# A change to a kernel

A Trainium2 kernel in raw Bass. Each change is traced through the code before it is run; then its result is given, and at the end why.

## The inputs

From the reference program:

~~~python
D_MODEL = 1024
BATCH = 1
SEQ = 1024
DEPTH = 1
DEC_BATCH = 8
DEC_SEQ = 1
PAST_LEN = 2048
PAGE_SIZE = 128
HEAD_DIM = 64
MIX_WIDTH = D_MODEL
N_HEADS_A = MIX_WIDTH // 2 // HEAD_DIM
N_HEADS_B = MIX_WIDTH // 2 // HEAD_DIM
N_KV_B = N_HEADS_B // 4
GQA_GROUP = N_HEADS_B // N_KV_B
A_PATTERNS = ((128, 1), (512, 4), (2048, 16))
A_WINDOW_MAX = 2048
B_WINDOW = 128
BLK = 128
D_FF = 2816
NUM_BUCKETS = 32
MAX_DISTANCE = 2048
N_HEADS_TOTAL = N_HEADS_A + N_HEADS_B
ALPHA = (2 * DEPTH) ** 0.25
BETA = (8 * DEPTH) ** -0.25
LN_EPS = 1e-5
NEG = -1e30
SCALE = HEAD_DIM ** -0.5
PROJ_COLS = 3 * N_HEADS_A * HEAD_DIM + N_HEADS_B * HEAD_DIM + 2 * N_KV_B * HEAD_DIM
kernel_name = "hymba_dilated_swa_sink_macaron_deepnorm_step"
~~~

The reference program's inputs, by name, type and shape:

~~~text
x_prompt: float32 [1, 1024, 1024]
x_sample: float32 [8, 1, 1024]
cache_a_k: float32 [1, 8, 2048, 8, 64]
cache_a_v: float32 [1, 8, 2048, 8, 64]
cache_b_k: float32 [1, 8, 128, 2, 64]
cache_b_v: float32 [1, 8, 128, 2, 64]
c_prompt: float32 [1, 1024]
c_sample: float32 [8, 1024]
rel_bias: float32 [32, 16]
w_ada: float32 [1, 1024, 9216]
b_ada: float32 [1, 9216]
ffn1_wg: float32 [1, 1024, 2816]
ffn1_wu: float32 [1, 1024, 2816]
ffn1_wd: float32 [1, 2816, 1024]
w_in: float32 [1, 1024, 2304]
w_out: float32 [1, 1024, 1024]
sinks: float32 [1, 8]
ffn2_wg: float32 [1, 1024, 2816]
ffn2_wu: float32 [1, 1024, 2816]
ffn2_wd: float32 [1, 2816, 1024]
ln_g: float32 [1, 3, 1024]
ln_b: float32 [1, 3, 1024]
~~~

## The kernel

This version passes the check below. Parts that the changes do not touch are left out, as marked.

~~~python
import math
from contextlib import ExitStack
import numpy as np
import concourse.bass as bass
from concourse import mybir
P = 128
D = 1024
KT = D // P
TP = 1024
NS = 8
T = TP + NS
TB = TP // P
NG = 3
# ... lines 14 to 16 left out
FT = FF // P
CH = FT // 2
HD = 64
NH = 8
PT = 18
TQA, TKA, TVA, TQB, TKB, TVB = 0, 4, 8, 12, 16, 17
MODS = 9
MT = MODS * KT
NC1 = 1 + NS
# ... lines 26 to 36 left out
        self.nc, self.base = nc, (nc.sbuf_base + 31) // 32 * 32
    def at(self, name, shape, dtype, offset):
        size = 4 * int(np.prod(shape[1:]))
        assert offset % 32 == 0 and self.base + offset + size <= self.nc.sbuf_usable_end, (name, offset, size)
        return self.nc.alloc_sbuf_tensor_at(name, shape, dtype, offset=self.base + offset)
# ... lines 42 to 60 left out
EXT = 3 * P
EXTA = TP + P
# ... lines 63 to 65 left out
    for kind, step in enumerate(STEPS_OF):
# ... lines 67 to 85 left out
def build(nc, io):
    ctx = ExitStack()
    with ctx:
        arena = Arena(nc)
        def sem(name):
            return ctx.enter_context(nc.semaphore(name))
        def dram(name, shape):
            return nc.dram_tensor(name, shape, F32, kind="Internal").ap()
        off = 0
        Y = arena.at("Y", [P, KT, T], F32, off); off += 4 * KT * T
        HOFF = off
# ... lines 97 to 101 left out
        def weight_slot(o):
            s = len(Whi)
            Whi.append(arena.at(f"Whi{s}", [P, KT, P], F32R, o))
            Wlo.append(arena.at(f"Wlo{s}", [P, KT, P], F32R, o + wbytes))
            return o + 2 * wbytes
        off = weight_slot(weight_slot(off))
        RAW = []
        for i in range(3):
            RAW.append(arena.at(f"RAW{i}", [P, KT, P], F32, off)); off += wbytes
        ident = arena.at("ident", [P, P], F32, off); off += 4 * P
        meanw = arena.at("meanw", [P, P], F32, off); off += 4 * P
        modT = arena.at("modT", [P, MT, NC1], F32, off); off += 4 * MT * NC1
# ... lines 114 to 121 stand in the diff
        yS = arena.at("yS", [P, KT, NS], F32, off); off += 4 * KT * NS
        yv = arena.at("yv", [P, 2, KT], F32, off); off += 4 * 2 * KT
        epst = arena.at("epst", [P, 8], F32, off); off += 32
        off = up32(off)
        BIG = off
        projT = arena.at("projT", [P, PT, T], F32, BIG)
        PROJ_END = BIG + up32(4 * PT * T)
        SIL, GF = [], []
        for i in range(2):
            SIL.append(arena.at(f"SIL{i}", [P, TG], F32, off)); off += up32(4 * TG)
# ... lines 132 to 137 stand in the diff
        for s in range(4):
            off = weight_slot(off)
        LNOFF = off
# ... lines 141 to 147 stand in the diff
            NT.append(arena.at(f"NT{i}", [P, KT, TG], F32, o)); o += 4 * KT * TG
        RSTD = []
        for g in range(NG):
            RSTD.append(arena.at(f"RSTD{g}", [P, TG], F32, o)); o += up32(4 * TG)
        SQ = arena.at("SQ", [P, KT, T], F32, HOFF + 4 * KT * T)
        XTOK = arena.at("XTOK", [P, TB, D], F32, HOFF)
# ... lines 154 to 159 stand in the diff
        bank = [psum[:, i, :] for i in range(8)]
        MISC = 7
        def group(g):
            return slice(g * TG, (g + 1) * TG)
        def mm3(pe, out, whi, wlo, xhi, xlo, first, last):
# ... lines 165 to 174 stand in the diff
        class Stream:
            def __init__(self, name):
                self.hi, self.ready = sem(name + "_w_hi"), sem(name + "_w_ready")
        class FFN:
            def __init__(self, n):
                self.n = n
                self.w = Stream(f"ffn{n}")
                self.up_done, self.down_done = sem(f"ffn{n}_up_done"), sem(f"ffn{n}_down_done")
                self.silu_done, self.gf_done = sem(f"ffn{n}_silu_done"), sem(f"ffn{n}_gf_done")
                self.g_hi, self.g_ready = sem(f"ffn{n}_g_hi"), sem(f"ffn{n}_g_ready")
                self.y_evac = sem(f"ffn{n}_y_evac")
# ... lines 186 to 194 left out
        ffn = {1: FFN(1), 2: FFN(2)}
# ... lines 196 to 204 left out
        ORDER = ["ffn1", "proj", "wout", "ffn2"]
        proj_done, proj_evac = sem("proj_done"), sem("proj_evac")
        wout_done, wout_evac = sem("wout_done"), sem("wout_evac")
        ln_mean, ln_centered, ln_squared, ln_var = (sem(x) for x in ("ln_mean", "ln_centered", "ln_squared", "ln_var"))
        ln_std, ln_rstd, ln_scaled, ln_hi = (sem(x) for x in ("ln_std", "ln_rstd", "ln_scaled", "ln_hi"))
        ln_lo, ln_y, ln_small = (sem(x) for x in ("ln_lo", "ln_y", "ln_small"))
        resid_done = sem("resid_done")
        class Norm:
            def __init__(self, i):
                self.i, self.norm, self.mod = i, i > 0, i < 3
            def at(self, g):
                return NG * self.i + g + 1
            def n_at(self, g):
                return NG * (self.i - 1) + g + 1
            def half_at(self, g, half):
                return 2 * (NG * self.i + g) + half + 1
        init = Norm(0)
# ... lines 222 to 228 left out
        def split_hi(act, phase, slot, raw, use):
            act.wait_ge(raw_in[raw], use * RAW_STEP[phase] + RAW_STEP[phase] + RAW_BEFORE[phase][raw])
            act.activation(Whi[slot][:, :, :], RAW[raw][:, :, :], ACT.Copy).then_inc(W[phase].hi, 1)
# ... lines 232 to 235 left out
        def after_phase(sp, phase):
            i = ORDER.index(phase)
            if i:
                before = ORDER[i - 1]
                ring = 3 if before.startswith("ffn") else 2
                sp.wait_ge(W[before].ready, PIECES[before] + ring)
        def ffn_fetch_chunk(sp, x, c, slots=range(6)):
            for s in slots:
                fetch(sp, f"ffn{x.n}", x.source(2 * c, s), 6 * c + s, s % 3, 2 * c + s // 3)
# ... lines 245 to 248 left out
                eng.wait_ge(x.down_done, UNIT_D * c + UNIT_D)
        def ffn_split_hi(act, x, c, s):
            ffn_slot_free(act, x, c, s)
# ... lines 252 to 259 stand in the diff
                    if g == 0:
                        pe.wait_ge(x.w.ready, 6 * c + 3 + 2 * (j + 1))
                    if j == 0:
                        pe.wait_ge(ln_lo, INPUT[f"ffn{x.n}"].half_at(g, 1))
                    pe.wait_ge(x.gf_done, 6 * c + u + 1)
                    for bk, s in ((gate, 2 * j), (up, 2 * j + 1)):
                        for k in range(KT):
# ... lines 267 to 274 stand in the diff
                for d in range(KT):
                    v = KT * g + d
                    bk = bank[4 + v % 3]
                    pe.wait_ge(x.y_evac, UNIT_D * c + v + 1)
                    for j in range(2):
# ... lines 280 to 287 stand in the diff
        def ffn_act(act, x, c, more):
            for u in range(6):
                act.wait_ge(x.up_done, 6 * c + u + 7)
# ... lines 291 to 294 left out
                act.activation(Ghi[u // 3][:, group(u % 3)], GF[u % 2][:, :], ACT.Copy).then_inc(x.g_hi, 1)
                if more and u == 2:
                    for s in (0, 1):
                        ffn_split_hi(act, x, c + 1, s)
# ... lines 299 to 305 stand in the diff
                dve.wait_ge(x.silu_done, 6 * c + u + 1)
# ... lines 307 to 316 stand in the diff
                    bk = bank[4 + v % 3]
                    n = TG if g < NG - 1 else PG
                    cols = slice(g * TG, g * TG + n)
                    dve.wait_ge(x.down_done, UNIT_D * c + v + UNIT_D + 1)
                    last = dve.scalar_tensor_tensor(Y[:, d, cols], bk[:, 0:n], G9[:, d, 0:1], Y[:, d, cols],
                                                    ALU.mult, ALU.add)
# ... lines 323 to 330 stand in the diff
            for u in range(6):
                j, g = u // 3, u % 3
                pool.wait_ge(x.g_hi, 6 * c + u + 1)
                pool.tensor_tensor(Glo[j][:, group(g)], GF[u % 2][:, :], Ghi[j][:, group(g)].bitcast(F32),
                                   ALU.subtract).then_inc(x.g_ready, 1)
                if more and u == 2:
                    for s in (0, 1):
                        ffn_split_lo(pool, x, c + 1, s)
# ... lines 339 to 378 stand in the diff
            o = MT + (3 * KT if what == "b" else 0) + i * KT
            return vecT[:, o:o + KT]
        prep_steps = [0]
        def prep(dve, shift, scale, norm, last_norm=False):
            def step(ins):
                prep_steps[0] += 1
                ins.then_inc(mod_prep, 1)
                dve.wait_ge(mod_prep, prep_steps[0])
            if scale is not None:
                step(dve.tensor_scalar(A9[:, :, :], mod(scale), 1.0, None, ALU.add))
            if norm is None:
                step(dve.tensor_copy(B9[:, :, :], mod(shift)))
                return
            g, b = lnv("g", norm), lnv("b", norm)
            if scale is not None:
                step(dve.tensor_tensor(B9[:, :, :], A9[:, :, :], b.unsqueeze(2).to_broadcast([P, KT, NC1]), ALU.mult))
                step(dve.tensor_tensor(B9[:, :, :], B9[:, :, :], mod(shift), ALU.add))
                step(dve.tensor_tensor(A9[:, :, :], A9[:, :, :], g.unsqueeze(2).to_broadcast([P, KT, NC1]), ALU.mult))
            a = 1.0 if last_norm else ALPHA
            step(dve.tensor_scalar(yv[:, 0, :], g, a, None, ALU.mult))
            step(dve.tensor_scalar(yv[:, 1, :], b, a, None, ALU.mult))
        def prep_gate(dve, which, factor):
            for ins in (lambda: dve.tensor_scalar(G9[:, :, :], mod(which), factor, None, ALU.mult),
                        lambda: dve.memset(yS[:, :, :], 0.0)):
                prep_steps[0] += 1
                ins().then_inc(mod_prep, 1)
                dve.wait_ge(mod_prep, prep_steps[0])
        def samples_in(dve):
            for ins in (lambda: dve.tensor_tensor(yS[:, :, :], yS[:, :, :], G9[:, :, 1:], ALU.mult),
                        lambda: dve.tensor_tensor(Y[:, :, TP:], Y[:, :, TP:], yS[:, :, :], ALU.add)):
                prep_steps[0] += 1
                ins().then_inc(mod_prep, 1)
# ... lines 411 to 415 left out
        def mean_pe(pe, n, g):
            sum_pe(pe, bank[MEAN_BANK[g]][:, 0:TG], lambda k: Y[:, k, group(g)]).then_inc(ln_mean, 1)
        def var_pe(pe, n, g):
            pe.wait_ge(ln_squared, n.n_at(g))
            sum_pe(pe, bank[VAR_BANK[g]][:, 0:TG], lambda k: SQ[:, k, group(g)]).then_inc(ln_var, 1)
# ... lines 421 to 435 left out
        def scaled(dve, n, g):
            def step(ins):
                small_steps[0] += 1
                ins.then_inc(ln_small, 1)
                dve.wait_ge(ln_small, small_steps[0])
            cols = PG if g == NG - 1 and n.mod else TG
            own = slice(g * TG, g * TG + cols)
            if n.norm:
                dve.wait_ge(ln_std, n.n_at(g))
                dve.reciprocal(RSTD[g][:, :], RSTD[g][:, :]).then_inc(ln_rstd, 1)
                dve.wait_ge(ln_rstd, n.n_at(g))
                dve.wait_ge(ln_centered, n.n_at(g))
            if n.mod and g == 2:
                dve.wait_ge(ln_lo, n.half_at(0, 1))
            if n.mod and g == NG - 1:
                ys, ts = Y[:, :, TP:], NT[g % 2][:, :, PG:]
                if n.norm:
                    step(dve.tensor_tensor(ts, ys, RSTD[g][:, PG:].unsqueeze(1).to_broadcast([P, KT, NS]), ALU.mult))
                    step(dve.tensor_tensor(ts, ts, A9[:, :, 1:], ALU.mult))
                else:
                    step(dve.tensor_tensor(ts, ys, A9[:, :, 1:], ALU.mult))
                step(dve.tensor_tensor(ts, ts, B9[:, :, 1:], ALU.add))
            if not n.norm:
                for k in range(KT):
                    last = dve.tensor_scalar(NT[g % 2][:, k, 0:cols], Y[:, k, own], A9[:, k, 0:1], B9[:, k, 0:1],
                                             ALU.mult, ALU.add)
                    if k % 4 == 3:
                        last.then_inc(ln_scaled, 1)
                return
            for k in range(KT):
                out = NT[g % 2][:, k, 0:cols] if n.mod else Y[:, k, own]
                gain = A9[:, k, 0:1] if n.mod else yv[:, 0, k:k + 1]
                last = dve.scalar_tensor_tensor(out, Y[:, k, own], gain, RSTD[g][:, 0:cols], ALU.mult, ALU.mult)
                if k % 4 == 3:
                    last.then_inc(ln_small if n.mod else ln_scaled, 1)
            if n.mod:
                for k in range(KT):
                    if k % 4 == 0:
                        small_steps[0] += 1
                        dve.wait_ge(ln_small, small_steps[0])
                    last = dve.tensor_scalar(NT[g % 2][:, k, 0:cols], NT[g % 2][:, k, 0:cols], B9[:, k, 0:1], None, ALU.add)
                    if k % 4 == 3:
                        last.then_inc(ln_scaled, 1)
# ... lines 479 to 487 left out
        def norm_y(dve, n, g):
            dve.wait_ge(ln_scaled, n.half_at(g, 1))
# ... lines 490 to 503 left out
        def square(act, n, g):
            act.wait_ge(ln_centered, n.n_at(g))
            act.activation(SQ[:, :, group(g)], Y[:, :, group(g)], ACT.Square).then_inc(ln_squared, 1)
        def std(act, n, g):
            act.wait_ge(ln_var, n.n_at(g))
            act.activation(RSTD[g][:, :], bank[VAR_BANK[g]][:, 0:TG], ACT.Sqrt, bias=epst[:, 0:1]).then_inc(ln_std, 1)
        def input_hi(act, n, g, half):
            ks = slice(4 * half, 4 * half + 4)
            act.wait_ge(ln_scaled, n.half_at(g, half))
            if n.mod:
                last = act.activation(Hhi[:, ks, group(g)], NT[g % 2][:, ks, :], ACT.Copy)
            else:
                for k in range(KT)[ks]:
                    y = Y[:, k, group(g)]
                    last = act.activation(y, y, ACT.Identity, bias=yv[:, 1, k:k + 1])
            last.then_inc(ln_hi, 1)
        def norm_act(act, n):
            if not n.norm:
# ... lines 522 to 527 stand in the diff
            std(act, n, 0)
            if n.i == 1:
# ... lines 530 to 538 left out
            if n.i == 3:
                out_half(act, 0, 1)
# ... lines 541 to 553 stand in the diff
                act.wait_ge(done, NG * (2 * i + j) - NG)
            split_hi(act, phase, j, j, i)
        def pair_pe(pe, phase, done, evac, i, h_numbers, h_sem):
            for j in range(2):
                pe.wait_ge(W[phase].ready, 2 * i + j + 3)
                for g in range(NG):
# ... lines 560 to 562 left out
                    for k in range(KT):
                        last = mm3(pe, bank[u][:, 0:TG], Whi[j][:, k, :], Wlo[j][:, k, :],
                                   Hhi[:, k, group(g)], Hlo[:, k, group(g)], k == 0, k == KT - 1)
                    last.then_inc(done, 1)
        def proj_fetch(sp, i):
            for j in range(2):
                sp.wait_ge(W["proj"].ready, 2 * i + j + 1)
                for k in (0, 4):
                    sp.dma_start(RAW[j][:, k:k + 4, :], win[:, k:k + 4, bass.ds((2 * i + j) * P, P)]).then_inc(raw_in[j], 16)
# ... lines 572 to 594 left out
        out_ready, out_pe, out_act = sem("out_ready"), sem("out_pe"), sem("out_act")
        out_slot = [sem(f"out_slot{i}") for i in range(4)]
        OUT_BANKS = ((3, 4), (0, 1))
        def wout_dve(dve, i):
            for j in range(2):
                for g in range(NG):
                    n = TG if g < NG - 1 else PG
                    d, cols = 2 * i + j, slice(g * TG, g * TG + n)
                    bk = bank[NG * j + g]
                    dve.wait_ge(wout_done, 6 * i + NG * j + g + 1)
                    last = dve.scalar_tensor_tensor(Y[:, d, cols], bk[:, 0:n], G9[:, d, 0:1], Y[:, d, cols],
                                                    ALU.mult, ALU.add)
                    if g == NG - 1:
                        last = dve.tensor_tensor(yS[:, d, :], yS[:, d, :], bk[:, PG:TG], ALU.add)
                    last.then_inc(wout_evac, 1)
        SCALE = HD ** -0.5
        bias_rows = dram("bias_rows", (P, NH * EXT))
# ... lines 612 to 622 stand in the diff
        VT = arena.at("VT", [P, TB, 10, HD], F32, o); o += 4 * TB * 10 * HD
        BIASA = arena.at("BIASA", [P, NH, TP], F32, o); o += 4 * NH * TP
# ... lines 625 to 628 left out
        assert o <= HOFF + 8 * KT * T
        o = MODROWOFF
# ... lines 631 to 646 left out
        kv_turned, kv_evac = sem("kv_turned"), sem("kv_evac")
        k_stored = [sem(f"k_stored{i}") for i in range(4)]
        v_stored = sem("v_stored")
        bb_in, ba_in, nsink_set = sem("bb_in"), sem("ba_in"), sem("nsink_set")
        s_done, s_read, exp_done = sem("s_done"), sem("s_read"), sem("exp_done")
        sink_sum, sink_exp, den_sum, rden_done, normed = (sem(x) for x in (
            "sink_sum", "sink_exp", "den_sum", "rden_done", "normed"))
        t_done, pv_done, o_evac_b, o_evac_a = sem("t_done"), sem("pv_done"), sem("o_evac_b"), sem("o_evac_a")
        t_evac = [sem("t_evac_act"), sem("t_evac_dve")]
        mix_split_hi, mix_split = sem("mix_split_hi"), sem("mix_split")
# ... lines 657 to 672 left out
        def scores_pe(pe, u, st):
# ... lines 674 to 688 left out
            else:
                t, first = u // TB - 1, 512 * st
# ... lines 691 to 696 left out
        def scores_dve(dve, u, st):
# ... lines 698 to 712 left out
            for e in range(2):
# ... lines 714 to 721 left out
                else:
                    first = 512 * st
# ... lines 724 to 730 left out
            if is_b(u) and st == 1:
                dve.wait_ge(s_read, 2 * m + 2)
                dve.tensor_tensor(U_SINK[:, u % 3, :], U_NEG[:, u % 3, :], sinkb[:, :], ALU.add).then_inc(sink_sum, 1)
# ... lines 734 to 752 left out
        def recip_dve(dve, u):
# ... lines 754 to 757 left out
            if is_b(u):
                dve.wait_ge(sink_exp, u + 1)
                dve.tensor_tensor(U_DEN[:, u % 3, :], U_DEN[:, u % 3, :], U_SINK[:, u % 3, :], ALU.add).then_inc(den_sum, 1)
# ... lines 761 to 911 left out
        def kv_sp(sp, b):
# ... lines 913 to 915 left out
            if b == TB - 1:
                sp.dma_start(io["bk_prompt"][0, 0].rearrange("t h d -> t (h d)"), KST[3][:, 512:640]).then_inc(out_stored, 16)
                sp.dma_start(io["bv_prompt"][0, 0], VT[:, b, NH:, 0:HD]).then_inc(out_stored, 16)
        def table_b_sp(sp):
            sp.wait_ge(bias_spread, 32)
            sp.dma_start(BIASB[:, :, :], bass.AP(bias_rows.tensor, P - 1, [[NH * EXT - 1, P], [EXT, NH], [1, 2 * P]])).then_inc(bb_in, 16)
            sp.dma_start(sinkb[:, :], bass.AP(io["sinks"].tensor, 0, [[0, P], [1, NH]])).then_inc(bb_in, 16)
        def table_a_sp(sp):
            sp.dma_start(BIASA[:, :, :], bass.AP(joint_rows.tensor, P - 1, [[NH * EXTA - 1, P], [EXTA, NH], [1, TP]])).then_inc(ba_in, 16)
# ... lines 925 to 955 left out
        samp_pe, samp_act, samp_dve = sem("samp_pe"), sem("samp_act"), sem("samp_dve")
        samp_done, new_out, new_in = (sem(x) for x in ("samp_done", "new_out", "new_in"))
        q_spread, q_copied, prd_own = sem("q_spread"), sem("q_copied"), sem("prd_own")
        samp_in = [sem(f"samp_in{i}") for i in range(3)]
        sampv_in = [sem(f"sampv_in{i}") for i in range(3)]
        BY_DVE = (2, 5)
        samp_tables = sem("samp_tables")
        prd_done, red_done, sampv_done = sem("prd_done"), sem("red_done"), sem("sampv_done")
# ... lines 964 to 980 left out
        def samp_outs_sp(sp):
            sp.wait_ge(samp_dve, samp_at["rows"])
            for name, t, w in (("ak_sample", TKA, 4), ("av_sample", TVA, 4), ("bk_sample", TKB, 1), ("bv_sample", TVB, 1)):
                sp.dma_start(io[name][0].rearrange("n t h d -> (n t) (h d)"), RS[:, t * P:(t + w) * P]).then_inc(out_stored, 16)
        def samp_tables_sp(sp):
            sp.wait_ge(kv_turned, TB)
            sp.wait_ge(bias_out, 80)
            sp.dma_start(who[:, :], io["const_who"]).then_inc(samp_tables, 16)
            sp.dma_start(SV1[:, SINK], bass.AP(io["sinks"].tensor, 0, [[0, NS], [1, NH], [1, 1]])).then_inc(samp_tables, 16)
            for k in range(4):
                sp.dma_start(SBIAS[:, k, :], bass.AP(bias_heads.tensor, k * NH * EXT + P - 1,
                                                     [[0, NS], [EXT, NH], [1, P + 1]])).then_inc(samp_tables, 16)
        def samp_new_sp(sp):
# ... lines 994 to 996 left out
            for a in range(2):
                sp.dma_start(SV1[:, 14 + a:15 + a], bass.AP(new_rows.tensor, a * ROWS, [[1, ROWS], [1, 1]])).then_inc(new_in, 16)
# ... lines 999 to 1016 left out
        def samp_sum_dve(dve, n):
# ... lines 1018 to 1024 left out
            dve.tensor_reduce(sT[:, 3, n, :], PRDB[n % 2][:, :, :], AXX, ALU.add).then_inc(red_done, 1)
# ... lines 1026 to 1070 left out
        def samp_dve_run(dve):
            def step(name, ins):
                ins.then_inc(samp_dve, 1)
# ... lines 1074 to 1097 left out
            step("bias", dve.tensor_tensor(SR[:, :, 0:P], bank[0][0:ROWS, :].rearrange("p (s k) -> p s k", s=4),
                                           SBIAS[:, :, 0:P], ALU.add))
# ... lines 1100 to 1138 left out
        def samp_act_run(act):
# ... lines 1140 to 1143 left out
            act.activation(SV1[:, EXPSINK], SV1[:, SINK], ACT.Exp, bias=SV1[:, 3:4]).then_inc(samp_act, 1)
        def out_half(eng, b, half):
# ... lines 1146 to 1151 left out
            out = dst[0:rows, half * 512:(half + 1) * 512]
            if half:
# ... lines 1154 to 1158 left out
        def _(sp):
            VA = VROW
            sp.dma_start(CROW[0:KT, :], io["c_prompt"].rearrange("n (k p) -> (n k) p", p=P)).then_inc(rows_in, 16)
            sp.dma_start(CROW[KT:, :], io["c_sample"].rearrange("n (k p) -> (n k) p", p=P)).then_inc(rows_in, 16)
# ... lines 1163 to 1195 stand in the diff
            for t in range(4):
                query_b_fetch(sp, t)
            proj_fetch(sp, PT // 2 - 1)
# ... lines 1199 to 1224 left out
            for b in range(TB):
                sp.wait_ge(out_ready, b + 1)
                sp.dma_start(io["y_prompt"][0, b * P:(b + 1) * P, :], OUTT[b % 4][:, :]).then_inc(out_slot[b % 4], 16)
            sp.wait_ge(out_ready, TB + 1)
            sp.dma_start(io["y_sample"].rearrange("n t d -> (n t) d"), OUTS[:, :]).then_inc(out_stored, 16)
# ... lines 1230 to 1233 left out
        def _(pool):
            pool.memset(ident[:, :], 0.0).then_inc(const_ready, 1)
            pool.wait_ge(const_ready, 1)
            pool.affine_select(out=ident[:, :], in_=ident[:, :], compare_op=ALU.not_equal, fill=1.0, base=0,
                               pattern=[[-1, P]], channel_multiplier=1).then_inc(const_ready, 1)
            pool.memset(meanw[:, :], 1.0 / D).then_inc(const_ready, 1)
            pool.memset(epst[:, :], EPS).then_inc(const_ready, 1)
            for name in ORDER:
                pool.sem_inc(W[name].ready, 3 if name.startswith("ffn") else 2)
# ... lines 1243 to 1251 stand in the diff
            for j in range(2):
                split_lo(pool, "proj", j, j, j)
            norm_pool(pool, ln[1])
            with pool.Fori(1, PT // 2) as i:
# ... lines 1256 to 1272 left out
            for s in range(6):
                ffn_split_lo(pool, ffn[2], 0, s)
            norm_pool(pool, ln[2])
            with pool.Fori(0, CH - 1) as c:
                ffn_pool(pool, ffn[2], c, True)
            ffn_pool(pool, ffn[2], CH - 1, False)
        XU = TB // 4 * KT
        @block.scalar
        def _(act):
            act.wait_ge(setup_pe, 2)
            act.wait_ge(setup_dve, 1)
            act.activation(siluT[:, :, 0:NC1].rearrange("p k n -> p n k"),
# ... lines 1285 to 1296 stand in the diff
                ffn_act(act, ffn[1], c, True)
            ffn_act(act, ffn[1], CH - 1, False)
            act.wait_ge(ffn[1].up_done, 6 * CH + 6)
# ... lines 1300 to 1302 left out
            with act.Fori(0, PT // 2 - 1) as i:
# ... lines 1304 to 1330 left out
            act.wait_ge(ffn[2].up_done, 6 * CH + 6)
# ... lines 1332 to 1335 left out
        def _(dve):
# ... lines 1337 to 1339 left out
            dve.sem_inc(ada_evac, 1)
            dve.sem_inc(proj_evac, 6)
            dve.sem_inc(wout_evac, 6)
            dve.memset(siluT[:, :, :], 0.0).then_inc(setup_dve, 1)
# ... lines 1344 to 1372 stand in the diff
            prep(dve, 3, 4, 0)
            prep_gate(dve, 5, 1.0)
            norm_dve(dve, ln[1])
# ... lines 1376 to 1380 left out
            with dve.Fori(0, KT // 2) as i:
# ... lines 1382 to 1393 left out
            dve.wait_ge(ffn[2].y_evac, UNIT_D * CH + 3)
# ... lines 1395 to 1401 left out
        def _(pe):
# ... lines 1403 to 1405 left out
            pe.sem_inc(ada_done, 3)
            pe.wait_ge(const_ready, 4)
            pe.wait_ge(rows_in, 80)
            nv = MT + 6 * KT
            pe.transpose(bank[0][:, 0:nv], VROW[:, :], ident[0:nv, 0:nv]).then_inc(setup_pe, 1)
# ... lines 1411 to 1434 stand in the diff
                pe.matmul(bank[3 + k][0:2 * NH, 0:EXT], REL[:, :], HOT[:, k, :], start=True, stop=True)
# ... lines 1436 to 1446 stand in the diff
            with pe.Fori(0, PT // 2) as i:
                pair_pe(pe, "proj", proj_done, proj_evac, i, lo, ln_lo)
            pe.wait_ge(proj_evac, NG * PT + 6)
# ... lines 1450 to 1469 left out
            for b in range(TB + 1):
                cols = slice(b * P, (b + 1) * P) if b < TB else slice(TP, T)
                rows = P if b < TB else NS
                pe.wait_ge(ln_hi, ln[3].half_at(min((b * P + rows - 1) // TG, NG - 1), 1))
# ... lines 1474 to 1479 left out
def kernel(**inputs):
# ... lines 1481 to 1485 left out
    arrays, io = {}, {}
    for name, a in list(inputs.items()) + list(constants().items()):
        a = _np.ascontiguousarray(a)
        arrays[f"in_{name}"] = a
        io[name] = nc.dram_tensor(f"in_{name}", a.shape, _mybir.dt.from_np(a.dtype), kind="ExternalInput").ap()
    for name, shape in OUTPUTS:
        io[name] = nc.dram_tensor(f"out_{name}", shape, _mybir.dt.float32, kind="ExternalOutput").ap()
# ... lines 1493 to 1495 left out
~~~

## The check

Each version is built for the chip and then run in the instruction-level simulator with its race detector on. The run must end, and the outputs must be finite and agree with the reference within bounds. A version can fail by a data race, a semaphore race, a deadlock, NaN or inf, wrong values, a read of memory that it has not written, or a refusal by the build. The simulator fills memory that was never written with NaN and refuses most reads of bytes that still belong to an earlier tile.

## Change 1, to the kernel above

~~~diff
--- before.py
+++ after.py
@@ -114,8 +114,7 @@
         vecT = arena.at("vecT", [P, MT + 6 * KT], F32, off); off += 4 * (MT + 6 * KT)
         SILUOFF = off
         siluT = arena.at("siluT", [P, KT, 32], F32, off); off += 4 * KT * 32
-        MODROWOFF = off
-        modrow = arena.at("modrow", [96, 2 * P], F32, off); off += 4 * 2 * P
+        MODROWOFF = off; off += 4 * 2 * P
         A9 = arena.at("A9", [P, KT, NC1], F32, off); off += 4 * KT * NC1
         B9 = arena.at("B9", [P, KT, NC1], F32, off); off += 4 * KT * NC1
         G9 = arena.at("G9", [P, KT, NC1], F32, off); off += 4 * KT * NC1
@@ -132,6 +131,7 @@
         for i in range(2):
             GF.append(arena.at(f"GF{i}", [P, TG], F32, off)); off += up32(4 * TG)
         Ghi, Glo = [], []
+        GOFF = off
         for j in range(2):
             Ghi.append(arena.at(f"Ghi{j}", [P, T], F32R, off)); off += 4 * T
             Glo.append(arena.at(f"Glo{j}", [P, T], F32R, off)); off += 4 * T
@@ -141,7 +141,7 @@
         ADA = []
         o = LNOFF
         for i in range(3):
-            ADA.append(arena.at(f"ADA{i}", [P, KT, 2 * P], F32, o)); o += 4 * KT * 2 * P
+            ADA.append(arena.at(f"ADA{i}", [P, KT // 2, 512], F32, o)); o += 2 * KT * 512
         o = LNOFF
         NT = []
         for i in range(2):
@@ -154,6 +154,11 @@
         XSMP = arena.at("XSMP", [NS, D], F32, HOFF + 4 * TB * D)
         VROW = arena.at("VROW", [MT + 6 * KT, P], F32, HOFF + 4 * TB * D + 4 * D)
         CROW = arena.at("CROW", [NC1 * KT, P], F32, HOFF + 4 * TB * D + 4 * D + 4 * P)
+        o = HOFF + 4 * TB * D + 4 * D + 8 * P
+        ADA4 = [arena.at("ADA4_0", [P, KT, 512], F32, o), arena.at("ADA4_1", [P, KT, 512], F32, LNOFF),
+                arena.at("ADA4_2", [P, KT, 512], F32, LNOFF + 16384), arena.at("ADA4_3", [P, KT, 512], F32, GOFF)]
+        modrow = arena.at("modrow", [96, 512], F32, LNOFF + 32768)
+        TABLES = o + 16384
         OUTT = [arena.at(f"OUTT{i}", [P, D], F32, HOFF + 4 * D * i) for i in range(4)]
         OUTS = arena.at("OUTS", [NS, D], F32, HOFF + 16 * D)
         psum = ctx.enter_context(nc.psum_tensor("psum", [P, 8, 512], F32))
@@ -165,10 +170,13 @@
             pe.matmul(out, whi, xhi, start=first, stop=False)
             pe.matmul(out, whi, xlo, start=False, stop=False)
             return pe.matmul(out, wlo, xhi, start=False, stop=last)
-        rows_in, x_in, const_ready = sem("rows_in"), sem("x_in"), sem("const_ready")
+        rows_in, xs_in, const_ready = sem("rows_in"), sem("xs_in"), sem("const_ready")
+        x_in = [sem(f"x_in{h}") for h in range(2)]
         setup_pe, setup_act, setup_dve = sem("setup_pe"), sem("setup_act"), sem("setup_dve")
+        ada4_in = [sem(f"ada4_in{i}") for i in range(4)]
         ada_in = [sem(f"ada_in{i}") for i in range(3)]
         ada_done, ada_evac, ada_turned = sem("ada_done"), sem("ada_evac"), sem("ada_turned")
+        ada4_done = sem("ada4_done")
         mod_prep = sem("mod_prep")
         raw_in = [sem(f"raw_in{i}") for i in range(3)]
         out_stored = sem("out_stored")
@@ -252,8 +260,10 @@
             split_hi(act, f"ffn{x.n}", s, s % 3, 2 * c + s // 3)
         def ffn_split_lo(pool, x, c, s):
             split_lo(pool, f"ffn{x.n}", s, s % 3, 6 * c + s)
-        def ffn_pe(pe, x, c, ada=None, norm=None):
+        def ffn_pe(pe, x, c, ada=(), norm=None):
             for j in range(2):
+                if j and len(ada) == 2:
+                    ada_pe(pe, *ada[0])
                 for g in range(NG):
                     u = 3 * j + g
                     gate, up = bank[2 * (u % 2)], bank[2 * (u % 2) + 1]
@@ -267,8 +277,8 @@
                             last = mm3(pe, bk[:, 0:TG], Whi[s][:, k, :], Wlo[s][:, k, :],
                                        Hhi[:, k, group(g)], Hlo[:, k, group(g)], k == 0, k == KT - 1)
                     last.then_inc(x.up_done, 1)
-            if ada is not None:
-                ada_pe(pe, ada)
+            if ada:
+                ada_pe(pe, *ada[-1])
             pe.wait_ge(x.w.ready, 6 * c + 3 + 6)
             for g in range(NG):
                 pe.wait_ge(x.g_ready, 6 * c + g + 6)
@@ -280,8 +290,8 @@
                         last = mm3(pe, bk[:, 0:TG], Whi[4 + j][:, d, :], Wlo[4 + j][:, d, :],
                                    Ghi[j][:, group(g)], Glo[j][:, group(g)], j == 0, j == 1)
                     last.then_inc(x.down_done, 1)
-                if ada is not None and g == 0:
-                    ada_turn_pe(pe, ada)
+                    if v == 2 and ada and ada[-1][2]:
+                        ada_turn_pe(pe, ada[-1][0])
                 if norm is not None and g:
                     pe.wait_ge(x.y_evac, UNIT_D * (CH - 1) + KT * g + 3)
                     mean_pe(pe, norm, g - 1)
@@ -299,7 +309,7 @@
             if more:
                 for s in range(2, 6):
                     ffn_split_hi(act, x, c + 1, s)
-        def ffn_dve(dve, x, c, ada=None, before=None, norm=None):
+        def ffn_dve(dve, x, c, ada=(), before=None, norm=None):
             for u in range(6):
                 if before is not None and u < NG:
                     norm_y(dve, before, u)
@@ -307,10 +317,15 @@
                 dve.wait_ge(x.g_ready, 6 * c + u + 1)
                 dve.tensor_tensor(GF[u % 2][:, :], SIL[u % 2][:, :], bank[2 * (u % 2) + 1][:, 0:TG],
                                   ALU.mult).then_inc(x.gf_done, 1)
-            if ada is not None:
-                ada_dve(dve, ada)
+            turns = ada and ada[-1][2]
+            if turns:
+                ada_dve(dve, ada[-1][0])
             if before is not None:
                 dve.wait_ge(ln_y, before.at(NG - 1))
+            if len(ada) == 2:
+                ada_turn_dve(dve, *ada[-1][:2])
+                dve.wait_ge(ada_evac, 2 * ada[-1][0] + 7)
+                prep_gate(dve, 2, 0.5)
             for g in range(NG):
                 for d in range(KT):
                     v = KT * g + d
@@ -323,8 +338,8 @@
                     if g == NG - 1:
                         last = dve.tensor_tensor(yS[:, d, :], yS[:, d, :], bk[:, PG:TG], ALU.add)
                     last.then_inc(x.y_evac, 1)
-                if ada is not None and g == 0:
-                    ada_turn_dve(dve, ada)
+                    if d == 2 and g == 0 and turns and len(ada) == 1:
+                        ada_turn_dve(dve, *ada[-1][:2])
                 if norm is not None and g == 1:
                     center(dve, norm, 0)
         def ffn_pool(pool, x, c, more):
@@ -339,40 +354,66 @@
             if more:
                 for s in range(2, 6):
                     ffn_split_lo(pool, x, c + 1, s)
-        ADA_FIRST = 4
-        ADA_ALL = MT // 6
         wada = io["w_ada"][0].rearrange("(k p) n -> p k n", p=P)
-        def ada_fetch(sp, m):
+        def ada4_fetch(sp, pair, half):
+            ks = slice(4 * half, 4 * half + 4)
+            for b in (2 * pair, 2 * pair + 1):
+                sp.dma_start(ADA4[b][:, ks, :], wada[:, ks, b * 512:b * 512 + 512]).then_inc(ada4_in[2 * pair + half], 16)
+        def ada4_pe(pe, pair):
+            pe.wait_ge(ada_evac, 2 * pair + 1)
+            for k in range(KT):
+                if k % 4 == 0:
+                    pe.wait_ge(ada4_in[2 * pair + k // 4], 32)
+                for i in range(2):
+                    last = pe.matmul(bank[MISC][32 * i:32 * i + 32, :], siluT[:, k, :], ADA4[2 * pair + i][:, k, :],
+                                     start=(k == 0), stop=(k == KT - 1))
+            last.then_inc(ada4_done, 1)
+            pe.wait_ge(ada_evac, 2 * pair + 2)
+            for j in range(4):
+                last = pe.transpose(bank[MISC][:, 64 * j:64 * j + 64], modrow[0:64, j * P:(j + 1) * P],
+                                    ident[0:64, 0:64])
+            last.then_inc(ada_turned, 1)
+        def mod_add(dve, first, blocks):
+            out = modT[:, bass.ds(4 * first, 4 * blocks), :].rearrange("p (i j) n -> p i j n", j=4)
+            bias = vecT[:, bass.ds(4 * first, 4 * blocks)].rearrange("p (i j) -> p i j", j=4)
+            turned = bank[MISC][:, 0:128 * blocks].rearrange("p (j i n) -> p i j n", j=4, i=blocks)[:, :, :, 0:NC1]
+            for i in range(blocks):
+                last = dve.tensor_tensor(out[:, i], turned[:, i], bias[:, i].unsqueeze(2).to_broadcast([P, 4, NC1]),
+                                         ALU.add)
+            last.then_inc(ada_evac, 1)
+        def ada4_dve(dve, pair):
+            dve.wait_ge(ada4_done, pair + 1)
+            dve.tensor_copy(modrow[0:64, :], bank[MISC][0:64, :]).then_inc(ada_evac, 1)
+            dve.wait_ge(ada_turned, pair + 1)
+            mod_add(dve, 2 * pair, 2)
+        def ada_fetch(sp, base, q, half):
             for i in range(3):
-                sp.wait_ge(ada_done, 3 * m + i + 1)
-                sp.dma_start(ADA[i][:, :, :], wada[:, :, bass.ds((6 * m + 2 * i) * P, 2 * P)]).then_inc(ada_in[i], 16)
-        def ada_pe(pe, m):
-            pe.wait_ge(ada_evac, 2 * m + 1)
+                sp.wait_ge(ada_done, 3 * q + i + 1)
+                sp.dma_start(ADA[i][:, :, :], wada[:, 4 * half:4 * half + 4, bass.ds((base + i) * 512, 512)]
+                             ).then_inc(ada_in[i], 16)
+        def ada_pe(pe, group, base, half):
+            if half == 0:
+                pe.wait_ge(ada_evac, 2 * group + 5)
             for i in range(3):
-                pe.wait_ge(ada_in[i], 16 * m + 16)
-            for k in range(KT):
+                pe.wait_ge(ada_in[i], 32 * group + 16 * half + 16)
+            for k in range(4):
                 for i in range(3):
-                    ins = pe.matmul(bank[MISC][32 * i:32 * i + 32, 0:2 * P], siluT[:, k, :], ADA[i][:, k, :],
-                                    start=(k == 0), stop=(k == KT - 1))
-                    if k == KT - 1:
+                    ins = pe.matmul(bank[MISC][32 * i:32 * i + 32, :], siluT[:, 4 * half + k, :], ADA[i][:, k, :],
+                                    start=(half == 0 and k == 0), stop=(half == 1 and k == 3))
+                    if k == 3:
                         ins.then_inc(ada_done, 1)
-        def ada_turn_pe(pe, m):
-            pe.wait_ge(ada_evac, 2 * m + 2)
-            for j in range(2):
+        def ada_turn_pe(pe, group):
+            pe.wait_ge(ada_evac, 2 * group + 6)
+            for j in range(4):
                 last = pe.transpose(bank[MISC][:, 96 * j:96 * j + 96], modrow[:, j * P:(j + 1) * P],
                                     ident[0:96, 0:96])
             last.then_inc(ada_turned, 1)
-        def ada_dve(dve, m):
-            dve.wait_ge(ada_done, 3 * m + 6)
-            dve.tensor_copy(modrow[:, :], bank[MISC][0:96, 0:2 * P]).then_inc(ada_evac, 1)
-        def ada_turn_dve(dve, m):
-            dve.wait_ge(ada_turned, m + 1)
-            for j in range(2):
-                bias = vecT[:, bass.ds(6 * m + j, 3, step=2)].unsqueeze(2).to_broadcast([P, 3, NC1])
-                last = dve.tensor_tensor(modT[:, bass.ds(6 * m + j, 3, step=2), :],
-                                         bank[MISC][:, 96 * j:96 * j + 96].rearrange("p (i n) -> p i n", n=32)[:, :, 0:NC1],
-                                         bias, ALU.add)
-            last.then_inc(ada_evac, 1)
+        def ada_dve(dve, group):
+            dve.wait_ge(ada_done, 6 * group + 9)
+            dve.tensor_copy(modrow[:, :], bank[MISC][0:96, :]).then_inc(ada_evac, 1)
+        def ada_turn_dve(dve, group, base):
+            dve.wait_ge(ada_turned, group + 3)
+            mod_add(dve, base, 3)
         def mod(i):
             return modT[:, i * KT:(i + 1) * KT, :]
         def lnv(what, i):
@@ -522,6 +563,7 @@
                 for g in range(NG):
                     for half in range(2):
                         input_hi(act, n, g, half)
+                    split_hi(act, "ffn1", 3 + g, g, 1)
                 return
             square(act, n, 0)
             square(act, n, 1)
@@ -541,13 +583,15 @@
                 out_half(act, 1, 1)
             input_hi(act, n, 2, 0)
             input_hi(act, n, 2, 1)
-        def norm_pool(pool, n):
+        def norm_pool(pool, n, split_after=None):
             for g in range(NG):
                 for half in range(2):
                     ks = slice(4 * half, 4 * half + 4)
                     pool.wait_ge(ln_hi, n.half_at(g, half))
                     pool.tensor_tensor(Hlo[:, ks, group(g)], NT[g % 2][:, ks, :], Hhi[:, ks, group(g)].bitcast(F32),
                                        ALU.subtract).then_inc(ln_lo, 1)
+                if split_after and g in split_after:
+                    ffn_split_lo(pool, ffn[1], 0, split_after[g])
         win = io["w_in"][0].rearrange("(k p) n -> p k n", p=P)
         def pair_split_hi(act, phase, done, i, j):
             if done is not None:
@@ -612,11 +656,11 @@
         joint_rows = dram("joint_rows", (P, NH * EXTA))
         bias_heads = dram("bias_heads", (4, NH * EXT))
         joint_heads = dram("joint_heads", (1, NH * EXTA))
-        HOT = arena.at("HOT", [33, 4, EXT], F32, BIG)
-        REL = arena.at("REL", [33, 2 * NH], F32, BIG + 4 * 4 * EXT)
-        HOTJ = arena.at("HOTJ", [33, EXTA], F32, BIG + 4 * 4 * EXT + 64)
-        BROW = arena.at("BROW", [2 * NH, 4, EXT], F32, PROJ_END + 6656)
-        BROWJ = arena.at("BROWJ", [2 * NH, EXTA], F32, PROJ_END + 6656 + 16 * EXT)
+        HOT = arena.at("HOT", [33, 4, EXT], F32, TABLES)
+        REL = arena.at("REL", [33, 2 * NH], F32, TABLES + 4 * 4 * EXT)
+        HOTJ = arena.at("HOTJ", [33, EXTA], F32, TABLES + 4 * 4 * EXT + 64)
+        BROW = arena.at("BROW", [2 * NH, 4, EXT], F32, TABLES)
+        BROWJ = arena.at("BROWJ", [2 * NH, EXTA], F32, TABLES + 16 * EXT + 64)
         rel_in, bias_mm, bias_ev, one_set = (sem(x) for x in ("rel_in", "bias_mm", "bias_ev", "one_set"))
         bias_out, bias_spread = sem("bias_out"), sem("bias_spread")
         o = HOFF
@@ -1163,33 +1207,45 @@
             sp.dma_start(VA[0:MT, :], io["b_ada"].rearrange("l (k p) -> (l k) p", p=P)).then_inc(rows_in, 16)
             sp.dma_start(VA[MT:MT + 3 * KT, :], io["ln_g"].rearrange("l i (k p) -> (l i k) p", p=P)).then_inc(rows_in, 16)
             sp.dma_start(VA[MT + 3 * KT:, :], io["ln_b"].rearrange("l i (k p) -> (l i k) p", p=P)).then_inc(rows_in, 16)
-            ada_fetch(sp, 0)
-            sp.dma_start(XTOK[:, :, :], io["x_prompt"][0].rearrange("(b p) d -> p b d", p=P)).then_inc(x_in, 16)
-            sp.dma_start(XSMP[:, :], io["x_sample"].rearrange("n t d -> (n t) d")).then_inc(x_in, 16)
+            for h in range(2):
+                sp.dma_start(XTOK[:, 4 * h:4 * h + 4, :], io["x_prompt"][0, 512 * h:512 * h + 512].rearrange(
+                    "(b p) d -> p b d", p=P)).then_inc(x_in[h], 16)
+            sp.dma_start(XSMP[:, :], io["x_sample"].rearrange("n t d -> (n t) d")).then_inc(xs_in, 16)
             sp.dma_start(HOT[:, :, :], io["const_hot"]).then_inc(rel_in, 16)
             sp.dma_start(HOTJ[:, :], io["const_joint"]).then_inc(rel_in, 16)
             sp.wait_ge(one_set, 1)
             sp.dma_start(REL[0:32, :], io["rel_bias"]).then_inc(rel_in, 16)
+            ada4_fetch(sp, 0, 0)
+            ada4_fetch(sp, 0, 1)
+            ada4_fetch(sp, 1, 0)
             ffn_fetch_chunk(sp, ffn[1], 0, range(0, 3))
-            ada_fetch(sp, 1)
-            ada_fetch(sp, 2)
-            ffn_fetch_chunk(sp, ffn[1], 0, range(3, 6))
-            ada_fetch(sp, 3)
+            ada4_fetch(sp, 1, 1)
             sp.wait_ge(bias_ev, 1)
             for k in range(4):
                 h = NH if k == 3 else 0
                 sp.dma_start(bias_heads[k].rearrange("(h e) -> h e", h=NH), BROW[h:h + NH, k, :]).then_inc(bias_out, 16)
             sp.dma_start(joint_heads.rearrange("o (h e) -> (o h) e", h=NH), BROWJ[0:NH, :]).then_inc(bias_out, 16)
+            ffn_fetch_chunk(sp, ffn[1], 0, range(3, 6))
+            sp.wait_ge(ln_lo, init.half_at(NG - 1, 1))
+            ada_fetch(sp, 4, 0, 0)
+            ada_fetch(sp, 4, 1, 1)
+            ffn_fetch_chunk(sp, ffn[1], 1)
+            ada_fetch(sp, 7, 2, 0)
             sp.wait_ge(bias_out, 80)
             sp.dma_start(bias_rows, bass.AP(bias_heads.tensor, 3 * NH * EXT, [[0, P], [1, NH * EXT]])).then_inc(bias_spread, 16)
             sp.dma_start(joint_rows, bass.AP(joint_heads.tensor, 0, [[0, P], [1, NH * EXTA]])).then_inc(bias_spread, 16)
-            sp.wait_ge(ln_lo, init.half_at(NG - 1, 1))
-            ada_fetch(sp, ADA_FIRST)
-            with sp.Fori(0, ADA_ALL - ADA_FIRST - 1) as c:
-                ffn_fetch_chunk(sp, ffn[1], c + 1)
-                ada_fetch(sp, c + ADA_FIRST + 1)
-            with sp.Fori(ADA_ALL - ADA_FIRST - 1, CH - 1) as c:
-                ffn_fetch_chunk(sp, ffn[1], c + 1)
+            ffn_fetch_chunk(sp, ffn[1], 2)
+            ada_fetch(sp, 7, 3, 1)
+            with sp.Fori(2, 4) as g:
+                ffn_fetch_chunk(sp, ffn[1], 2 * g - 1)
+                ada_fetch(sp, 3 * g + 4, 2 * g, 0)
+                ffn_fetch_chunk(sp, ffn[1], 2 * g)
+                ada_fetch(sp, 3 * g + 4, 2 * g + 1, 1)
+            for half in range(2):
+                ffn_fetch_chunk(sp, ffn[1], 7 + half)
+                ada_fetch(sp, 15, 8 + half, half)
+            with sp.Fori(9, CH) as c:
+                ffn_fetch_chunk(sp, ffn[1], c)
             after_phase(sp, "proj")
             with sp.Fori(0, TQB // 2) as i:
                 proj_fetch(sp, i)
@@ -1243,9 +1299,11 @@
             for n in (1, 2):
                 pool.sem_inc(ffn[n].g_ready, 2)
             pool.memset(REL[:, :], 1.0).then_inc(one_set, 1)
-            for s in range(6):
+            for s in range(3):
                 ffn_split_lo(pool, ffn[1], 0, s)
-            norm_pool(pool, init)
+            pool.wait_ge(bias_out, 80)
+            norm_pool(pool, init, {1: 3, 2: 4})
+            ffn_split_lo(pool, ffn[1], 0, 5)
             with pool.Fori(0, CH - 1) as c:
                 ffn_pool(pool, ffn[1], c, True)
             ffn_pool(pool, ffn[1], CH - 1, False)
@@ -1285,12 +1343,12 @@
                            bank[1][:, 0:NC1 * KT].rearrange("p (n k) -> p n k", k=KT), ACT.Silu).then_inc(setup_act, 1)
             for u in range(XU):
                 act.wait_ge(setup_pe, 3 + u)
-                k, h = u // 2, u % 2
+                k, h = u % KT, u // KT
                 act.activation(Y[:, k, h * 512:(h + 1) * 512], bank[2 + u % 4][:, :], ACT.Copy).then_inc(setup_act, 1)
             act.wait_ge(setup_pe, 3 + XU)
             act.activation(Y[:, :, TP:], bank[6][:, 0:KT * NS].rearrange("p (k n) -> p k n", n=NS),
                            ACT.Copy).then_inc(setup_act, 1)
-            for s in range(6):
+            for s in range(3):
                 split_hi(act, "ffn1", s, s % 3, s // 3)
             norm_act(act, init)
             with act.Fori(0, CH - 1) as c:
@@ -1344,29 +1402,28 @@
             dve.wait_ge(setup_pe, 1)
             dve.tensor_copy(vecT[:, :], bank[0][:, 0:MT + 6 * KT]).then_inc(setup_dve, 1)
             dve.wait_ge(setup_dve, 2)
-            with dve.Fori(0, ADA_FIRST) as m:
-                ada_dve(dve, m)
-                ada_turn_dve(dve, m)
-            dve.wait_ge(ada_evac, 2 * ADA_FIRST + 1)
-            prep(dve, 0, 1, None)
-            prep_gate(dve, 2, 0.5)
-            dve.wait_ge(setup_act, 2 + XU)
-            scaled(dve, init, 0)
-            scaled(dve, init, 1)
             dve.wait_ge(bias_mm, 1)
             for k in range(4):
                 dve.tensor_copy(BROW[:, k, :], bank[3 + k][0:2 * NH, 0:EXT])
             for k in range(3):
                 last = dve.tensor_copy(BROWJ[:, k * EXT:(k + 1) * EXT], bank[k][0:2 * NH, 0:EXT])
             last.then_inc(bias_ev, 1)
-            scaled(dve, init, 2)
-            ffn_dve(dve, ffn[1], 0, ADA_FIRST, before=init)
-            with dve.Fori(1, ADA_ALL - ADA_FIRST) as c:
-                ffn_dve(dve, ffn[1], c, c + ADA_FIRST)
-            with dve.Fori(ADA_ALL - ADA_FIRST, CH - 1) as c:
-                ffn_dve(dve, ffn[1], c)
+            ada4_dve(dve, 0)
+            ada4_dve(dve, 1)
+            dve.wait_ge(ada_evac, 5)
+            prep(dve, 0, 1, None)
+            dve.wait_ge(setup_act, 2 + XU)
+            for g in range(NG):
+                scaled(dve, init, g)
+            ffn_dve(dve, ffn[1], 0, ((0, 4, 0), (0, 4, 1)), before=init)
+            with dve.Fori(1, 4) as g:
+                ffn_dve(dve, ffn[1], 2 * g - 1, ((g, 3 * g + 4, 0),))
+                ffn_dve(dve, ffn[1], 2 * g, ((g, 3 * g + 4, 1),))
+            for half in range(2):
+                ffn_dve(dve, ffn[1], 7 + half, ((4, 15, half),))
+            ffn_dve(dve, ffn[1], 9)
             ffn_dve(dve, ffn[1], CH - 1, norm=ln[1])
-            dve.wait_ge(ada_evac, 2 * ADA_ALL + 1)
+            dve.wait_ge(ada_evac, 15)
             dve.wait_ge(ffn[1].y_evac, UNIT_D * CH + 3)
             samples_in(dve)
             dve.sem_inc(resid_done, 1)
@@ -1411,24 +1468,21 @@
             nc_ = NC1 * KT
             pe.transpose(bank[1][:, 0:nc_], CROW[:, :], ident[0:nc_, 0:nc_]).then_inc(setup_pe, 1)
             pe.wait_ge(setup_act, 1)
-            ada_pe(pe, 0)
-            ada_turn_pe(pe, 0)
-            pe.wait_ge(x_in, 32)
             for u in range(XU):
-                k, h = u // 2, u % 2
+                k, h = u % KT, u // KT
+                if k == 0:
+                    pe.wait_ge(x_in[h], 16)
                 if u >= 4:
                     pe.wait_ge(setup_act, 1 + u - 3)
                 for b in range(4):
                     last = pe.transpose(bank[2 + u % 4][:, b * P:(b + 1) * P],
                                         XTOK[:, 4 * h + b, k * P:(k + 1) * P], ident[:, :])
                 last.then_inc(setup_pe, 1)
+            pe.wait_ge(xs_in, 16)
             for k in range(KT):
                 last = pe.transpose(bank[6][:, k * NS:(k + 1) * NS], XSMP[:, k * P:(k + 1) * P],
                                     ident[0:NS, 0:NS])
             last.then_inc(setup_pe, 1)
-            with pe.Fori(1, ADA_FIRST) as m:
-                ada_pe(pe, m)
-                ada_turn_pe(pe, m)
             pe.wait_ge(rel_in, 48)
             pe.wait_ge(setup_act, 2 + XU)
             for k in range(4):
@@ -1436,11 +1490,16 @@
             for k in range(3):
                 last = pe.matmul(bank[k][0:2 * NH, 0:EXT], REL[:, :], HOTJ[:, k * EXT:(k + 1) * EXT], start=True, stop=True)
             last.then_inc(bias_mm, 1)
+            ada4_pe(pe, 0)
+            ada4_pe(pe, 1)
             pe.wait_ge(bias_ev, 1)
-            with pe.Fori(0, ADA_ALL - ADA_FIRST) as c:
-                ffn_pe(pe, ffn[1], c, c + ADA_FIRST)
-            with pe.Fori(ADA_ALL - ADA_FIRST, CH - 1) as c:
-                ffn_pe(pe, ffn[1], c)
+            ffn_pe(pe, ffn[1], 0, ((0, 4, 0), (0, 4, 1)))
+            with pe.Fori(1, 4) as g:
+                ffn_pe(pe, ffn[1], 2 * g - 1, ((g, 3 * g + 4, 0),))
+                ffn_pe(pe, ffn[1], 2 * g, ((g, 3 * g + 4, 1),))
+            for half in range(2):
+                ffn_pe(pe, ffn[1], 7 + half, ((4, 15, half),))
+            ffn_pe(pe, ffn[1], 9)
             ffn_pe(pe, ffn[1], CH - 1, norm=ln[1])
             norm_pe(pe, ln[1])
             lo = [ln[1].half_at(g, 1) for g in range(NG)]
~~~

### Trace

1. Hunks in order.
 - Arena: `modrow` becomes [96,512] at LNOFF+32768. `GOFF` is added. `ADA` becomes three [P,4,512] buffers. `ADA4_0..3` and `TABLES` are added.
 - Semaphores: `x_in` becomes two, and `xs_in`, `ada4_in[4]` and `ada4_done` are added.
 - `ffn_pe`/`ffn_dve`: `ada` becomes a tuple of (group, base, half). The turn moves to v==2. Chunk 0 takes two halves and then runs `prep_gate(2)`.
 - New `ada4_*`, `mod_add` and half-group `ada_*`, all on bank 7 (`MISC`).
 - `norm_act`/`norm_pool`: splits 3..5 are interleaved with the first norm.
 - HOT/REL/HOTJ and BROW/BROWJ move to `TABLES`.
 - SP order, Pool, ACT (k/h order, three early splits), DVE setup order and PE setup order change.

2. Space. TB=8, so `ADA4_0` is at HOFF+32768+4096+1024 = HOFF+37888 and ends at HOFF+54272 = TABLES. HOT takes 4*4*384 = 6144, REL 64, HOTJ 4608, so the end is HOFF+65088. Hhi plus Hlo occupy 8*8*1032 = 66048. CROW ends at 37888, so nothing that is live together overlaps there. `ADA4_3` at GOFF needs 16384 and the four G buffers cover 16512. NT plus RSTD end at LNOFF+22016+4128 = LNOFF+26144, below `modrow` at 32768. `modrow` ends at LNOFF+34816 = BIG+89600; the old BROWJ ended at BIG+74304+17408 = BIG+91712. The space fits.

3. Does BROW overwrite HOT too early? BROW and BROWJ lie over HOT and HOTJ. DVE does `dve.wait_ge(bias_mm, 1)`, which the last bias matmul increments. The Trainium skill's TensorE page states that matmuls start and complete in program order, so all HOT reads are over. Closed. Hlo later covers BROW; `pool.wait_ge(bias_out, 80)` before `norm_pool` orders that against the five stores.

4. `ada4` counts. `ada4_in[2*pair+half]` receives two DMAs, 32 in all, and `pe.wait_ge(ada4_in[...], 32)` takes the full count. `ada_evac` starts at 1. Pair 0: PE waits 1, DVE makes 2, PE waits 2 and transposes, `mod_add` makes 3. Pair 1 ends at 5, which is `dve.wait_ge(ada_evac, 5)`. The copy into `modrow` for pair 1 follows `ada_turned` 1. Blocks 0..3 give tiles 0..15, which `prep(0, 1)` reads.

5. Groups. Group 0 waits 5, then 6, and ends at 7, as `2*0+7` asks. Group 4 ends at 15, as the last wait asks. `ada_done` starts at 3; `6*group+9` is 9 after two halves. `ada_in[i]` is 32*group+16*half+16. `ada_turned` is group+3 after the two pairs. Bases 4,7,10,13,15 would skip blocks; the loop gives 3*g+4 for g=1..3 = 7,10,13, with 16 expected next rather than 15.

6. Is base 15 for group 4 a fault? Group 3 with base 13 covers blocks 13..15, and base 15 covers 15..17. There are 9*1024/512 = 18 blocks, 0..17. Groups 0..3 cover 4..15, so block 15 is simply computed twice with the same value, and the step-5 word "skip" is wrong: nothing is skipped. Tiles 60..63 are rewritten with equal numbers.

7. `mod_add` layout. Transposes put j at column 64*j or 96*j, with i at 32*i. The rearrange `(j i n)` with j=4 and n=32 matches for 256 and 384 columns. Outputs stay in one bank of 512 fp32. Partition starts 0, 32 and 64 are separate quadrants, so the open groups do not clear each other.

8. Chunk 0 deadlock question. PE runs half 0 between j=0 and j=1, half 1 after j=1, then v=0..2 (`y_evac` starts with 3, waits 1..3) and the turn. DVE copies `modrow`, then waits `ada_turned` 3 before evacuating any v. PE reaches v=2 without DVE's evacuation. In later chunks DVE evacuates d=0..2 and then waits for the turn, which PE issued after v=2. No cycle.

9. SP, ACT and Pool. SP waits `bias_ev` before chunk 0 slots 3..5. `bias_ev` needs PE's bias matmuls, whose inputs are all issued earlier. Pool splits slots 0..2 before waiting `bias_out`. ACT's split 3 follows `input_hi` of g=0; DVE's third `scaled` waits only for Pool's g=0. SP's `ada_fetch(7, 2, 0)` needs chunk 0 on PE only. No cycle appears; the inside of `fetch` is left out.

10. LN buffers. `scaled` writes NT over `ADA4_1/2` after `ada_evac` 5, hence after PE's reads. ADA fetches follow `ln_lo` of the last half, when Pool has read NT. Closed.

11. Removed waits on PE. The old PE ran `ada_pe(pe, 0)` and `ada_turn_pe(pe, 0)` before anything else. The turn waited `ada_evac` 2, which DVE raised only after its `dve.tensor_copy(vecT[:, :], bank[0][:, 0:MT + 6 * KT])`. That wait was what put DVE's read of bank 0 before later PE writes of bank 0. The new PE has no `ada_evac` wait before the bias matmuls; `ada4_pe` now comes after them.

12. Does another line restore the order? PE's bias part writes `bank[k][0:2 * NH, 0:EXT]` for k=0, in partitions 0..15 and columns 0..383. The copy reads bank 0, columns 0..119, all partitions. PE's waits before it: `const_ready` 4, `rows_in` 80, `setup_act` 1 to 18, `x_in[h]` 16, `xs_in` 16, `rel_in` 48.
 - ACT waits `setup_pe` and `setup_dve` 1. The first increment of `setup_dve` is the `siluT` memset, which DVE issues before the copy; the copy itself raises it to 2, and only DVE waits for 2.
 - `rel_in` goes back to SP, and `one_set` to Pool. `x_in` and `xs_in` go back to SP alone.
 - The copy's other effects are on `vecT`, which only DVE reads in this stretch.
 So nothing lets PE know that DVE has read bank 0.

13. Could bank 0's own transpose or bank order cover it? `setup_pe` 1 orders the transpose before the copy, not the copy before the matmul. The X transposes use banks 2..5, XSMP bank 6 and CROW bank 1; none waits on DVE's copy. In time the copy would normally be long done, since sixteen ACT evacuations precede the matmul, but that is timing. The Trainium skill's PSUM page asks that PSUM be semaphore-guarded by bank and quadrant.

14. Banks 1 to 6 in the same part: bank 1 is read by ACT before `setup_act` 1, and banks 2..6 by ACT before 18. Only bank 0 is left bare. DVE's BROWJ reads precede `bias_ev`, which PE awaits before `ffn_pe`.

15. Forecast. The arithmetic, buffers and semaphore counts hold. The one open pair is DVE's read of bank 0 for `vecT` against PE's HOTJ matmul into bank 0, left unordered when the `ada` rounds moved behind the bias matmuls. A race detector that follows semaphores would report it on any schedule. One that looks only at overlap in time could let it by. A data race is the likely first failure.

Verdict before the run: it fails with a data race (chance of passing: 24 in 100).

### Result

The version failed with a data race.

~~~text
PsumBankConflict: PSUM bank conflict (core 0): PE WRITE(psum) and the earlier DVE READ(psum) both use PSUM bank 0, partitions 0-31, and nothing orders them: the earlier instruction is DVE instruction #2 and engine PE is only synchronized with DVE instructions through #1.
Prior Instruction I-2398 : DVE TensorCopy wait:S[setup_pe]>=1 out=[dt.float32@vecT_62_set:[[120, 128], [1, 120]]] in=[dt.float32@psum_set:[[4096, 128], [1, 120]]]  update:S[setup_dve]++1
Current Instruction I-4821 :  PE Matmult out=[dt.float32@psum_set:[[4096, 16], [1, 384]]] in=[dt.float32@HOTJ_113_set:[[1152, 33], [1, 384]], dt.float32@REL_112_set:[[16, 33], [1, 16]]] start_tensor_calc=True stop_tensor_calc=True tile_size=(64, 32) tile_position=(0, 0) 
~~~

## Trying a fix

Steps 11 to 14 found it: the message's DVE TensorCopy into `vecT` (`setup_dve`++1) is the unordered read; the PE Matmult with `HOTJ` and `REL` is the bank 0 write. PE needs DVE #2 but knows only #1. Waiting for `setup_dve` 2 before the bias matmuls supplies that.

~~~diff
--- before.py
+++ after.py
@@ -1484,4 +1484,5 @@
                                     ident[0:NS, 0:NS])
             last.then_inc(setup_pe, 1)
+            pe.wait_ge(setup_dve, 2)
             pe.wait_ge(rel_in, 48)
             pe.wait_ge(setup_act, 2 + XU)
~~~

The `siluT` memset and the `vecT` copy raise `setup_dve` to 2, so PE's wait includes the bank 0 read. DVE's copy needs only `setup_pe` 1, which PE has already issued, so no cycle arises. Banks 1 to 6 are covered by `setup_act`, and no buffer moves. The remaining risk is a second fault, hidden until now, in the new `ada` rounds or in left-out lines; the printed counts and overlays agree. Chance of passing: 82 in 100.

The patched version passed the check.

The run confirms that waiting for `setup_dve` 2 closes the reported pair and that no second fault showed in the simulator; it was not run on a chip. The patch cures the fault. Standing ahead of all the bias matmuls, it also holds back those into banks 3 to 6, which do not touch bank 0, so their overlap with the copy is given up. By the printed code, the same wait between the two bias loops, just before the `HOTJ` matmuls, would also order the pair; that version was not run.

## Why change 1 failed

The rule comes from the Trainium skill's PSUM page: accesses by two engines to one bank and quadrant must be ordered by a semaphore. Before the change, the `ada_evac` 2 wait in `ada_turn_pe(pe, 0)` gave that order. The page says an overlap raises `PSUM_COLLISION` and spoils data; on a chip a late copy would also read bias values. Whether the accesses would really meet there is not run.

The trace in hindsight. Steps 11 and 12 decided it: they name the lost wait and the exact pair in the message.

Step 5's "would skip blocks" is false, as step 6 itself found: bases 4, 7, 10, 13, 15 cover blocks 4 to 17, with block 15 done twice. Step 11's "before anything else" is false: the setup transposes and `pe.wait_ge(setup_act, 1)` came first.

The result settles step 15's doubt, since the message objects because "nothing orders them". The patched version adds only one wait, so its pass also covers the counts, overlays and deadlock questions of steps 2 to 10 in the simulator. Step 3's overlay and step 9's `fetch` rest partly on left-out lines.

To carry over. When a setup round is moved behind other work on an engine, list each wait that went with it and check whether that wait also ordered another engine's access to a PSUM bank and quadrant before an access to it that the engine now makes without that wait. If no other chain of semaphores gives the order, it must be put back.
